# Reordering of the seven half-size FFN products, with their operand sums, weight-ring sums and the first down-projection quads rescheduled to match

A Trainium2 kernel in raw Bass, reviewed for correctness before it was run.

## The reference

~~~python
import jax, jax.numpy as jnp
from jax import lax
import numpy as np
D_MODEL = 2048
BATCH = 1
SEQ = 512
DEPTH = 1
D_CONV = D_MODEL // 2
CONV_WIDTH = 31
D_POOL = D_MODEL // 2
POOL_WINDOWS = (2, 4, 8, 16)
N_POOL_GROUPS = len(POOL_WINDOWS)
POOL_GROUP_DIM = D_POOL // N_POOL_GROUPS
N_BRANCHES = 2
D_IN_PROJ = 2 * D_CONV + D_POOL + N_BRANCHES * D_MODEL
D_FF = 5632
FFN_CONV_WIDTH = 3
PLE_DIM = 256
EPS = 1e-6
kernel_name = "hybrid_conformer_pool_gated_block"
def rmsnorm(x, g):
    xf = x.astype(jnp.float32)
    y = xf * lax.rsqrt(jnp.mean(xf * xf, axis=-1, keepdims=True) + EPS) * g.astype(jnp.float32)
    return y.astype(x.dtype)
def layernorm(x, g, b):
    xf = x.astype(jnp.float32)
    mu = jnp.mean(xf, axis=-1, keepdims=True)
    var = jnp.mean(jnp.square(xf - mu), axis=-1, keepdims=True)
    y = (xf - mu) * lax.rsqrt(var + EPS) * g.astype(jnp.float32) + b.astype(jnp.float32)
    return y.astype(x.dtype)
def causal_depthwise_conv(u, w, b):
    k, c = w.shape
    y = lax.conv_general_dilated(
        u, w[:, None, :].astype(u.dtype),
        window_strides=(1,), padding=[(k - 1, 0)],
        dimension_numbers=("NWC", "WIO", "NWC"),
        feature_group_count=c)
    return y + b.astype(u.dtype)
def causal_pool_minus_self(u, window):
    uf = u.astype(jnp.float32)
    seq = uf.shape[1]
    cs = jnp.cumsum(uf, axis=1)
    shifted = jnp.pad(cs[:, :-window], ((0, 0), (window, 0), (0, 0)))
    count = jnp.minimum(jnp.arange(seq, dtype=jnp.float32) + 1.0, float(window))
    mean = (cs - shifted) / count[None, :, None]
    return (mean - uf).astype(u.dtype)
def setup_inputs(seed: int = 0) -> dict:
    key = jax.random.key(seed)
    ks = jax.random.split(key, 32)
    nrm = lambda k, shape, scale: jax.random.normal(k, shape, jnp.float32) * scale
    gain = lambda k, n: 1.0 + 0.01 * jax.random.normal(k, (n,), jnp.float32)
    return {
        "x": nrm(ks[0], (BATCH, SEQ, D_MODEL), 1.0),
        "p": nrm(ks[1], (DEPTH, BATCH, SEQ, PLE_DIM), 1.0),
        "mix_pre_g": gain(ks[2], D_MODEL),
        "w_in": nrm(ks[3], (D_MODEL, D_IN_PROJ), D_MODEL ** -0.5),
        "conv_a_w": nrm(ks[4], (CONV_WIDTH, D_CONV), CONV_WIDTH ** -0.5),
        "conv_a_b": nrm(ks[5], (D_CONV,), 0.01),
        "ln_a_g": gain(ks[6], D_CONV),
        "ln_a_b": nrm(ks[7], (D_CONV,), 0.01),
        "w_a_out": nrm(ks[8], (D_CONV, D_MODEL), D_CONV ** -0.5),
        "pool_w": nrm(ks[9], (N_POOL_GROUPS, POOL_GROUP_DIM, POOL_GROUP_DIM), POOL_GROUP_DIM ** -0.5),
        "pool_scale": 1.0 + 0.1 * jax.random.normal(ks[10], (D_POOL,), jnp.float32),
        "w_b_out": nrm(ks[11], (D_POOL, D_MODEL), D_POOL ** -0.5),
        "w_o": nrm(ks[12], (D_MODEL, D_MODEL), D_MODEL ** -0.5),
        "mix_post_g": gain(ks[13], D_MODEL),
        "ffn_pre_g": gain(ks[14], D_MODEL),
        "w_up": nrm(ks[15], (D_MODEL, 2 * D_FF), D_MODEL ** -0.5),
        "conv_f_w": nrm(ks[16], (FFN_CONV_WIDTH, 2 * D_FF), FFN_CONV_WIDTH ** -0.5),
        "conv_f_b": nrm(ks[17], (2 * D_FF,), 0.01),
        "w_down": nrm(ks[18], (D_FF, D_MODEL), D_FF ** -0.5),
        "ffn_post_g": gain(ks[19], D_MODEL),
        "w_ple": nrm(ks[20], (PLE_DIM, D_MODEL), PLE_DIM ** -0.5),
        "w_ple_gate": nrm(ks[21], (D_MODEL, D_MODEL), D_MODEL ** -0.5),
        "ple_post_g": gain(ks[22], D_MODEL),
    }
def reference(x, p, mix_pre_g, w_in, conv_a_w, conv_a_b, ln_a_g, ln_a_b, w_a_out,
              pool_w, pool_scale, w_b_out, w_o, mix_post_g, ffn_pre_g, w_up,
              conv_f_w, conv_f_b, w_down, ffn_post_g, w_ple, w_ple_gate, ple_post_g):
    bsz, seq, _ = x.shape
    for i in range(DEPTH):
        h = rmsnorm(x, mix_pre_g)
        proj = h @ w_in
        a_in, b_in, gates = jnp.split(proj, [2 * D_CONV, 2 * D_CONV + D_POOL], axis=-1)
        a_val, a_gate = jnp.split(a_in, 2, axis=-1)
        a = a_val * jax.nn.sigmoid(a_gate)
        a = causal_depthwise_conv(a, conv_a_w, conv_a_b)
        a = jax.nn.silu(layernorm(a, ln_a_g, ln_a_b))
        y_a = a @ w_a_out
        b_groups = b_in.reshape(bsz, seq, N_POOL_GROUPS, POOL_GROUP_DIM)
        pooled = jnp.stack(
            [causal_pool_minus_self(b_groups[:, :, g], w) for g, w in enumerate(POOL_WINDOWS)],
            axis=2)
        mixed = jnp.einsum("bsgc,gcd->bsgd", pooled, pool_w).reshape(bsz, seq, D_POOL)
        y_b = (mixed * pool_scale) @ w_b_out
        g_a, g_b = jnp.split(jax.nn.sigmoid(gates), N_BRANCHES, axis=-1)
        merged = g_a * y_a + g_b * y_b
        x = x + rmsnorm(merged @ w_o, mix_post_g)
        h2 = rmsnorm(x, ffn_pre_g)
        up = causal_depthwise_conv(h2 @ w_up, conv_f_w, conv_f_b)
        u_gate, u_val = jnp.split(up, 2, axis=-1)
        f = (jax.nn.gelu(u_gate, approximate=True) * u_val) @ w_down
        x = x + rmsnorm(f, ffn_post_g)
        e = (p[i] @ w_ple) * jax.nn.sigmoid(x @ w_ple_gate)
        x = x + rmsnorm(e, ple_post_g)
    return x
_drawn_inputs = setup_inputs
def setup_inputs(seed=0):
    import zlib
    import numpy as np
    out = dict(_drawn_inputs(seed))
    spreads = {}
    factors = {'mix_pre_g': 6.708,
     'conv_a_b': 23.226,
     'ln_a_g': 46.657,
     'ln_a_b': 49.544,
     'mix_post_g': 30.668,
     'ffn_pre_g': 36.441,
     'conv_f_b': 37.076,
     'ffn_post_g': 173.955,
     'ple_post_g': 200.0}
    for name, (base, spread) in spreads.items():
        noise = np.random.default_rng([zlib.crc32(name.encode()), seed]).standard_normal(out[name].shape)
        drawn = base * np.exp(spread * noise) if base else spread * noise
        out[name] = __import__('jax').numpy.asarray(drawn.astype(out[name].dtype))
    for name, factor in factors.items():
        out[name] = (out[name] * factor).astype(out[name].dtype)
    return out
~~~

## The kernel before

This version passed the check below.

Parts that the change does not touch are left out, as marked.

~~~python
from contextlib import ExitStack
import numpy as np
import concourse.bass as bass
from concourse import mybir
F32 = mybir.dt.float32
F32R = mybir.dt.float32r
ALU = mybir.AluOpType
ACT = mybir.ActivationFunctionType
AX = mybir.AxisListType
P = 128
TOK = 512
BLK = TOK // P
D = 2048
DC = D // P
W = 512
NG = D // W
H = D // 2
HC = H // P
FF = 5632
FC = FF // P
CONV_W = 31
PAD = CONV_W - 1
WINDOWS = (2, 4, 8, 16)
PGD = H // len(WINDOWS)
PPAD = 16
FTAPS = 3
PLE = 256
PLEC = PLE // P
EPS = 1e-6
GRP = 4
NGRP = FC // GRP
FIRST_SPLITS = (0, 1, 7, 8)
UNIT = 8 * P
RAW, SLOTS = 2, 4
U_A = 0
U_B = U_A + 4 * HC
U_M1 = U_B + 2 * HC + 2
U_M2 = U_M1 + 3 * DC
U_O = U_M2 + 3 * DC
U_F = U_O + 2 * DC
U_S = U_F + 4 * GRP
NS = FC - GRP
TOKH = TOK // 2
PRODUCTS = 7
W22, W11, T1, T2, T3, T4, W21 = range(PRODUCTS)
RING = 10
PASSES = (3, 3, 3, 2)
N_DOWN = PRODUCTS * NS
DOWN = lambda p: N_DOWN + 8 * sum(PASSES[:p])
U_D = U_S + N_DOWN
U_L = U_S + DOWN(len(PASSES))
U_G = U_L + 4
U_END = U_G + 2 * DC
T_A = 0
T_B = T_A + 2 * HC
T_M1 = T_B + HC
T_M2 = T_M1 + 2 * DC
T_O = T_M2 + 2 * DC
T_F = T_O + DC
T_D = T_F + 2 * GRP
T_G = T_D + DC * len(PASSES)
EARLY = 7
MAP_BANKS = (1, 4, 5, 6, 2, 3, 7, 0)
G_A, G_M1, G_M2, G_G = 0, HC, HC + DC, HC + 2 * DC
Q_O, Q_F, Q_E = HC, HC + DC, HC + 2 * DC
C_MIXPRE, C_FFNPRE, C_CAB = 0, DC, 2 * DC
C_LNG = C_CAB + HC
C_LNB = C_LNG + HC
C_PSC = C_LNB + HC
C_CAW = C_PSC + HC
C_CFB = C_CAW + CONV_W * HC
C_CFW = C_CFB + 2 * FC
C_ALL = C_CFW + FTAPS * 2 * FC
# ... lines 74 to 94 left out
class Tally:
    def __init__(self, eng, sem):
        self.eng, self.sem, self.at = eng, sem, At(0)
    def __call__(self, ins):
        ins.then_inc(self.sem, 1)
        self.at = self.at + 1
    def settle(self, but=0):
        self.eng.wait_ge(self.sem, (self.at + -but).value())
    def enter(self, i, per, start=0):
        self.base = self.at.c - start * per
# ... lines 105 to 108 left out
def build(nc, x, p, mix_pre_g, w_in, conv_a_w, conv_a_b, ln_a_g, ln_a_b, w_a_out, pool_w, pool_scale, w_b_out,
          w_o, mix_post_g, ffn_pre_g, w_up, conv_f_w, conv_f_b, w_down, ffn_post_g, w_ple, w_ple_gate,
          ple_post_g, out):
    x2_dram = nc.dram_tensor("x2_dram", (P, NG, BLK, W), F32, kind="Internal").ap()
    g_dram = nc.dram_tensor("g_dram", (FC // 4, P, 4, TOK), F32, kind="Internal").ap()
    rows_of = lambda a: a.rearrange("a (b t) (n f) -> t n (a b) f", t=P, f=W)
    ctx = ExitStack()
    with ctx:
        sem = lambda name: ctx.enter_context(nc.semaphore(name))
# ... lines 118 to 124 left out
        FULL = DC * TOK * 4
# ... lines 126 to 152 left out
        s3_raw = place("s3_raw", [P, HC, TOKH], F32, r4 + FULL // 4)
        s3_lo = place("s3_lo", [P, HC, TOKH], F32R, r4 + FULL // 4)
        s1_hi = place("s1_hi", [P, HC, TOKH], F32R, r4 + FULL // 2)
        s1_raw = place("s1_raw", [P, HC, TOKH], F32, r4 + 3 * FULL // 4)
        s1_lo = place("s1_lo", [P, HC, TOKH], F32R, r4 + 3 * FULL // 4)
        s2_hi = place("s2_hi", [P, HC, TOKH], F32R, r3)
        s2_raw = place("s2_raw", [P, HC, TOKH], F32, r3 + FULL // 4)
        s2_lo = place("s2_lo", [P, HC, TOKH], F32R, r3 + FULL // 4)
        s7_hi = place("s7_hi", [P, HC, TOKH], F32R, r3 + FULL // 2)
        s7_raw = place("s7_raw", [P, HC, TOKH], F32, r3 + 3 * FULL // 4)
        s7_lo = place("s7_lo", [P, HC, TOKH], F32R, r3 + 3 * FULL // 4)
        QUAD_AT = (r4, r4 + FULL // 2, r1, r1 + FULL // 2, r2, r2 + FULL // 2)
        q_hi = [place(f"q_hi{q}", [P, 4, TOK], F32R, at) for q, at in enumerate(QUAD_AT)]
        q_raw = [place(f"q_raw{q}", [P, 4, TOK], F32, at + FULL // 4) for q, at in enumerate(QUAD_AT)]
        q_lo = [place(f"q_lo{q}", [P, 4, TOK], F32R, at + FULL // 4) for q, at in enumerate(QUAD_AT)]
        e_buf = place("e_buf", [P, NG, BLK, W], F32, r4)
        par_nat = place("par_nat", [P, 7, P], F32, r5)
        gain0_nat = place("gain0_nat", [DC, P], F32, r5 + 4096)
        squares_out = place("squares_out", [P, NG, W], F32, r5 + D * 4)
        a_conv = place("a_conv", [P, HC, PAD + TOK], F32, r5)
        gain_o = place("gain_o", [P, NG, W], F32, r5)
# ... lines 174 to 204 left out
        RING_AT = [r6 + s * UNIT * 4 for s in range(4)] + [r_raw + s * UNIT * 4 for s in range(2)]
# ... lines 206 to 216 left out
        ps = ctx.enter_context(nc.psum_tensor("ps", [P, 8, TOK], F32))
# ... lines 218 to 253 left out
        def _(sp):
# ... lines 255 to 307 left out
            def ring_free(n):
# ... lines 309 to 314 left out
                else:
                    sp.wait_ge(units_done, U_S + n - RING + 1)
            def load_unit(n, src):
                ring_free(n)
                sp.dma_start(ring_raw[n % RING][:], src).then_inc(ring_in[n % RING], 16)
            def load_rows(n, w, k, col):
                ring_free(n)
                sp.dma_start(ring_raw[n % RING].rearrange("p (k n) -> p k n", n=W),
                             w[:, k:k + 2, col * W:(col + 1) * W]).then_inc(ring_in[n % RING], 16)
            for g in range(NS):
                n, gate, val = PRODUCTS * g, GRP + g, FC + GRP + g
                load_unit(n + W22, w_up[val, 1])
                load_unit(n + W11, w_up[gate, 0])
                load_unit(n + T1, w_up[val, 0])
                load_unit(n + T3, w_up[val, 0])
                load_unit(n + W21, w_up[gate, 1])
            for q, quads in enumerate(PASSES):
                for n in range(NG):
                    for v in range(2 * quads):
                        load_rows(DOWN(q) + 2 * quads * n + v, wdn, 4 * sum(PASSES[:q]) + 2 * v, n)
            for n in range(NG):
                load_rows(U_L - U_S + n, wpl, 0, n)
# ... lines 337 to 344 left out
        def _(pool):
            on_all = lambda g: g.partition_broadcast(P).rearrange("p (n f) -> p n f", f=W)
            nc.gpsimd.memset(ident[:], 0.0).then_inc(ident_zero, 1)
            pool.wait_ge(ident_zero, 1)
            nc.gpsimd.affine_select(out=ident[:], in_=ident[:], compare_op=ALU.not_equal, fill=1.0, base=0,
                                    pattern=[[-1, P]], channel_multiplier=1).then_inc(consts_ready, 1)
            nc.gpsimd.memset(ones[:], 1.0).then_inc(consts_ready, 1)
            nc.gpsimd.memset(eps[:], EPS).then_inc(consts_ready, 1)
            for t in range(PPAD):
                nc.gpsimd.memset(inv_count[:, t:t + 1], 1.0 / (t + 1)).then_inc(consts_ready, 1)
            pool.wait_ge(a_ready, HC)
            pool.dma_start(gain_o[:], on_all(mix_post_g)).then_inc(gain_o_in, 16)
            pool.wait_ge(x2_ready, NG * BLK)
            pool.dma_start(x2_dram, x2[:]).then_inc(x2_out, 16)
            def add_unit(n, src):
                pool.wait_ge(ring_in[n % RING], landed(n))
                pool.dma_start(ring_raw[n % RING][:], src, accum_op=ALU.add).then_inc(ring_added[n % RING], 16)
            def store_product(c):
                pool.wait_ge(ff_ready, c + 1)
                pool.dma_start(g_dram[c // 4, :, c % 4], (gelu_g, ff_prod)[c % 2][:]).then_inc(g_out[c % 2], 16)
            def load_quad(q, buffer):
                for c in range(4 * q, 4 * q + 4):
                    pool.wait_ge(g_out[c % 2], 16 * (c // 2 + 1))
                pool.dma_start(q_raw[buffer][:], g_dram[q]).then_inc(quad_in[q % 4], 16)
            for c in range(GRP):
                if c == GRP - 2:
                    add_unit(T1, w_up[GRP, 0])
                    add_unit(T3, w_up[FC + GRP, 1])
                store_product(c)
            for g in range(NS):
                n = PRODUCTS * (g + 1)
                if g < NS - 1:
                    add_unit(n + T1, w_up[GRP + g + 1, 0])
                    add_unit(n + T3, w_up[FC + GRP + g + 1, 1])
                if g > 0:
                    store_product(GRP + g - 1)
            last = U_S + PRODUCTS * (NS - 1)
            pool.wait_ge(units_done, last + W22 + 1)
            load_quad(0, 0)
            pool.wait_ge(units_done, last + T1 + 1)
            load_quad(1, 1)
            load_quad(2, 2)
            store_product(FC - 1)
            pool.wait_ge(units_done, last + W21 + 1)
            for q in range(3, 6):
                load_quad(q, q)
            pool.wait_ge(g_out[0], 16 * (FC // 2))
            pool.wait_ge(g_out[1], 16 * (FC // 2))
            pool.dma_start(p_nat[:], p.rearrange("z a (b t) d -> t (z a b) d", t=P)).then_inc(p_in, 16)
            pool.wait_ge(units_done, U_S + DOWN(1))
            for q in range(6, 9):
                load_quad(q, q - 6)
            pool.wait_ge(units_done, U_S + DOWN(2))
            for q in range(9, 11):
                load_quad(q, q - 5)
            pool.wait_ge(units_done, U_S + DOWN(3))
            pool.dma_start(gain_f[:], on_all(ffn_post_g)).then_inc(gain_f_in, 16)
            pool.wait_ge(x2_out, 16)
            for n in range(NG):
                pool.dma_start(x3[:, n], x2_dram[:, n]).then_inc(x2_in[n], 16)
            pool.wait_ge(units_done, U_G)
            pool.dma_start(gain_e[:], on_all(ple_post_g)).then_inc(gain_e_in, 16)
        @block.tensor
        def _(pe):
# ... lines 409 to 418 left out
            def chunk_products(o, u, k, hi, lo, chunks):
                last = products(o, u.slot(SLOTS), slice(k % 8 * P, (k % 8 + 1) * P), hi[:, k], lo[:, k], k == 0, k == chunks - 1)
                if k % 8 == 7:
                    last.then_inc(units_done, 1)
            def tile(u, t, hi, lo, chunks=DC, arrives=None, bank=None, banks=4, between=None):
                bank_free(t, banks)
# ... lines 425 to 432 left out
            def turn(src, base, c, bank0):
                if c >= BLK:
                    pe.wait_ge(turned_split, base + c - 3)
                n, q = c // 4, c % 4
                for b in range(BLK):
                    mm = pe.transpose(ps[:, bank0 + q, b * P:(b + 1) * P], src[:, n, b, q * P:(q + 1) * P], ident[:])
                mm.then_inc(turned, 1)
            def first_pair(u, src, base, arrived, tile_bank, turn_bank):
# ... lines 441 to 446 left out
                for k in range(DC):
                    if k % 4 == 2:
                        turns(k // 4 + 1)
                    pe.wait_ge(turned_split, base + k + 1)
                    for j in range(2):
                        if k % 8 == 0:
                            pe.wait_ge(lo_ready, u + 2 * (k // 8) + j + 1)
                        chunk_products(ps[:, tile_bank + j], At(u + 2 * (k // 8) + j), k, xg_hi, xg_lo, DC)
            def rows(u, t, bank0, x_hi, x_lo, chunks, wait=None, ahead=None, by_block=0):
# ... lines 456 to 458 left out
                for v, b in order:
# ... lines 460 to 474 left out
                    if b == BLK - 1:
                        last.then_inc(units_done, 1)
                    elif by_block and v == nv - 1:
                        last.then_inc(blocks_done, 1)
            def spread(n, bank):
                pe.wait_ge(diag_ready, n)
# ... lines 481 to 505 left out
            for c in range(HC):
# ... lines 507 to 518 left out
                if c % 4 == 3:
                    last.then_inc(units_done, 1)
            def branch(u, t, hi, lo, arrives=None, ahead_of_branch=None, within_gate=None, gate=True):
                if gate:
                    tile(u, t, xg_hi, xg_lo, between=within_gate)
# ... lines 524 to 558 left out
            operands = {
                W22: (lambda k: s3_hi[:, k], lambda k: s3_lo[:, k]),
                W11: (lambda k: xg_hi[:, k, 0:TOKH], lambda k: xg_lo[:, k, 0:TOKH]),
                T1: (lambda k: s1_hi[:, k], lambda k: s1_lo[:, k]),
                T2: (lambda k: s2_hi[:, k], lambda k: s2_lo[:, k]),
                T3: (lambda k: s7_hi[:, k], lambda k: s7_lo[:, k]),
                T4: (lambda k: xg_hi[:, HC + k, TOKH:], lambda k: xg_lo[:, HC + k, TOKH:]),
                W21: (lambda k: xg_hi[:, HC + k, 0:TOKH], lambda k: xg_lo[:, HC + k, 0:TOKH])}
            taken_at = {W22: 5, T1: 2, T2: 1, T3: 4, T4: 6, W21: 7}
            def product(g, idx):
                n = PRODUCTS * g + idx
                hi, lo = operands[idx]
                if g == 0:
                    pe.wait_ge(tiles_taken, T_F + idx + 1)
                elif idx == W11:
                    pe.wait_ge(p1_ready, g)
                else:
                    pe.wait_ge(c_taken, PRODUCTS * (g - 1) + taken_at[idx])
                pe.wait_ge(lo_ready, U_S + n + 1)
                o, s, w_low = ps[:, idx, 0:TOKH], (U_S + n) % SLOTS, ring_lo[n % RING]
                for k in range(HC):
                    cols = slice(k * P, (k + 1) * P)
                    pe.matmul(o, w_hi[:, s, cols], hi(k), start=k == 0, stop=False)
                    pe.matmul(o, w_hi[:, s, cols], lo(k), start=False, stop=False)
                    mm = pe.matmul(o, w_low[:, cols], hi(k), start=False, stop=k == HC - 1)
                mm.then_inc(units_done, 1)
            pe.wait_ge(s_split, 4)
            for g in range(NS):
                for idx in range(PRODUCTS):
                    product(g, idx)
            def turn_p():
                pe.wait_ge(p_in, 16)
                pe.wait_ge(tiles_taken, T_D + 3 * DC)
                for k in range(PLEC):
                    for b in range(BLK):
                        mm = pe.transpose(ps[:, 6 + k, b * P:(b + 1) * P], p_nat[:, b, k * P:(k + 1) * P], ident[:])
                mm.then_inc(p_turned, 1)
            def down(q, n):
# ... lines 597 to 602 left out
                for v, b in order:
# ... lines 604 to 612 left out
                    if v == 0:
                        if t + b >= T_D + 8:
                            pe.wait_ge(tiles_taken, t + b - 7)
                        else:
                            bank = 4 * n + b
                            if bank < PRODUCTS and bank != W11:
                                pe.wait_ge(c_taken, PRODUCTS * (NS - 1) + taken_at[bank])
                            elif bank == W11:
                                pe.wait_ge(p1_ready, NS)
                    o, tok, s, w_low = ps[:, 4 * (n % 2) + b], slice(b * P, (b + 1) * P), (U_S + m) % SLOTS, ring_lo[m % RING]
                    for kk in range(2):
# ... lines 624 to 627 left out
                    if b == BLK - 1:
                        mm.then_inc(units_done, 1)
                    elif by_block and v == nv - 1:
                        mm.then_inc(blocks_done, 1)
# ... lines 632 to 650 left out
            for n in range(NG):
                if n == 0:
                    pe.wait_ge(ple_taken, 4 * (NG - 1))
                if n == 1:
                    pe.wait_ge(turned_split, 3 * DC)
                rows(At(U_G + 8 * n), At(T_G + 4 * n) if n > 1 else None, 4 * (n % 2), x3_hi, x3_lo, DC,
                     wait=(turned_split, 2 * DC) if n == 0 else None, ahead=turns if n == 0 else None,
                     by_block=SLOTS if n == NG - 1 else 0)
        @block.scalar
        def _(act):
# ... lines 661 to 667 left out
            def split_ring(n):
                if n < N_DOWN and n % PRODUCTS in (T2, T4):
                    act.wait_ge(sum_ready, 2 * (n // PRODUCTS) + (1 if n % PRODUCTS == T2 else 2))
                elif adds(n):
                    act.wait_ge(ring_added[n % RING], added(n))
# ... lines 673 to 675 left out
            def step(u, ahead=True):
                act.wait_ge(units_done, (u + 1).value())
                if ahead:
                    split(u + SLOTS)
            def standard_deviation(total, src, blocks=slice(0, BLK)):
                f(std[:, blocks], src, ACT.Sqrt, bias=eps[:], scale=1.0 / total).then_inc(std_ready, 1)
            def row_squares_of(src, done):
# ... lines 683 to 690 left out
            def block_done(b, before, end):
                if b < BLK - 1:
                    act.wait_ge(blocks_done, before + b + 1)
                else:
                    act.wait_ge(units_done, end)
            def load_table(function):
                f(unused[:], eps[:], function).then_inc(table_loaded, 1)
# ... lines 698 to 758 left out
            for n in range(2):
                act.wait_ge(units_done, U_M1 + n + 1)
                for c in range(4 * n, 4 * n + 4):
                    f(mixed_hi[:, c], ps[:, MAP_BANKS[c]], ACT.Identity,
# ... lines 763 to 795 left out
            def merged_high(chunks):
                for c in chunks:
                    act.wait_ge(merged_ready, c + 1)
                    f(xg_hi[:, c], merged[:, c], ACT.Copy).then_inc(merged_hi_ready, 1)
            branch(At(U_M2), At(T_M2), within_gate=conv_branch_high)
            for m in range(1, 4):
# ... lines 802 to 843 left out
            def tap_of_tile(dst, src, c, j):
                act.wait_ge(tiles_taken, T_F + 2 * c + j + 1)
                first_tap(dst, src, c, j)
            def high_sum(dst, src, k):
                act.wait_ge(s_ready, k + 1)
                f(dst[:], src[:], ACT.Copy).then_inc(s_hi_ready, 1)
            for c in range(GRP):
                u = At(U_F + 4 * c)
                if c == 0:
                    step(u + 2)
                    step(u + 3)
                    tap_of_tile(gate_c, up_gate, c, 0)
                    gelu(c)
                else:
                    step(u)
                    step(u + 1)
                    tap_of_tile(gate_c, up_gate, c, 0)
                    step(u + 2)
                    gelu(c)
                    step(u + 3)
                if c == 2:
                    high_sum(s1_hi, s1_raw, 0)
                    high_sum(s7_hi, s7_raw, 1)
                tap_of_tile(val_c, up_val, c, 1)
                if c == 2:
                    high_sum(s2_hi, s2_raw, 2)
                    high_sum(s3_hi, s3_raw, 3)
            def step_ring(m):
                act.wait_ge(units_done, U_S + m + 1)
                split_ring(m + SLOTS)
            def quad_high(q):
                act.wait_ge(quad_in[q % 4], 16 * (q // 4 + 1))
                f(q_hi[q % 6 if q < 9 else q - 5][:], q_raw[q % 6 if q < 9 else q - 5][:], ACT.Copy).then_inc(quad_hi, 1)
            def val_tap(c):
                act.wait_ge(val_scaled, c - GRP + 1)
                first_tap(val_c, up_val, c, 1)
# ... lines 880 to 882 left out
            for g in range(NS):
# ... lines 884 to 891 left out
                step_ring(n + 1)
                if g > 0:
                    act.wait_ge(c_taken, PRODUCTS * g)
                f(p1[:], ps[:, W11, 0:TOKH], ACT.Copy).then_inc(p1_ready, 1)
                step_ring(n + 2)
                if g > 0:
                    gelu(before)
                step_ring(n + 3)
                step_ring(n + 4)
                if g == NS - 1:
                    quad_high(0)
                step_ring(n + 5)
            quad_high(1)
            step_ring(N_DOWN - 1)
            val_tap(FC - 1)
            gate_tap(FC - 1)
            quad_high(2)
            gelu(FC - 1)
            for q, quads in enumerate(PASSES):
                last_pass = q == len(PASSES) - 1
                for n in range(NG):
                    by_block = last_pass and n == NG - 1
                    for v in range(2 * quads - (2 if by_block else 0)):
                        step_ring(DOWN(q) + 2 * quads * n + v)
                        if last_pass and n == 0 and v == 0:
# ... lines 917 to 975 left out
        def _(dve):
# ... lines 977 to 981 left out
            def split(u):
# ... lines 983 to 986 left out
                s = u.slot(SLOTS)
                dve.tensor_tensor(w_lo[:, s], w_raw[:, u.slot(RAW)], as_f32(w_hi[:, s]), ALU.subtract).then_inc(lo_ready, 1)
            def split_ring(n):
                dve.wait_ge(hi_ready, U_S + n + 1)
                dve.tensor_tensor(ring_lo[n % RING][:], ring_raw[n % RING][:], as_f32(w_hi[:, (U_S + n) % SLOTS]),
                                  ALU.subtract).then_inc(lo_ready, 1)
            def scale_tile(dst, t, bank=None):
                dve.tensor_tensor(dst, ps[:, t.slot(4) if bank is None else bank], r_bc[:], ALU.mult).then_inc(tiles_taken, 1)
            def token_factors(n, blocks=slice(0, BLK)):
                dve.wait_ge(std_ready, n)
                op(dve.reciprocal(rstd[:, blocks], std[:, blocks]))
# ... lines 998 to 1006 left out
            def low(dst, src, hi, done):
                dve.tensor_tensor(dst, src, as_f32(hi), ALU.subtract).then_inc(done, 1)
            def scaled_low(dst, src, scale, hi, done):
                dve.scalar_tensor_tensor(out=dst, in0=src, scalar=scale, in1=as_f32(hi), op0=ALU.mult, op1=ALU.subtract).then_inc(done, 1)
            def add_rows(dst, src, b, base, done):
                dve.scalar_tensor_tensor(out=dst, in0=src, scalar=rstd[:, b:b + 1], in1=base, op0=ALU.mult, op1=ALU.add).then_inc(done, 1)
            def sum_groups(squares, blocks=slice(0, BLK)):
                dve.wait_ge(squares_ready, squares)
                dve.tensor_reduce(row_sum[:, blocks], sums[:, blocks], AX.X, ALU.add).then_inc(row_sums_ready, 1)
            def param(base, q):
                return par[:, q.c + base:q.c + base + 1] if q.i is None else par[:, bass.ds(q.i * q.k + (q.c + base), 1)]
# ... lines 1018 to 1039 left out
            op.settle()
            def conv_taps(c, first, last):
                chunk = lambda k: flat(a_conv[:, bass.ds(c, 1), k:k + TOK])
                both = (conv_acc[:], sq[:, 1])
# ... lines 1044 to 1092 left out
            TAPS_B = (0, 6, 12, 17, 22, 25, 28, 30, CONV_W)
            for c in range(HC):
# ... lines 1095 to 1112 left out
                dve.scalar_tensor_tensor(out=pool_f[:, w - 1:], in0=s[:, PPAD + w - 1:], scalar=1.0 / w,
                                         in1=u_pool[:, PPAD + w - 1:], op0=ALU.mult, op1=ALU.subtract).then_inc(pool_f_ready, 1)
                dve.wait_ge(pool_f_ready, c + 1)
            def gated(dst, t, sigmoids, done):
# ... lines 1117 to 1162 left out
            for j in range(4):
# ... lines 1164 to 1178 left out
                if j < 2:
                    for c in range(4 * j, 4 * j + 4):
                        dve.tensor_tensor(a_conv[:, c, PAD:], a_conv[:, c, PAD:], tmp[:], ALU.subtract).then_inc(centred, 1)
                    for c in range(4 * j, 4 * j + 4):
                        dve.wait_ge(squares_ready, c + 1)
                        if c > 0:
                            dve.wait_ge(squares_added, c)
                        dve.tensor_tensor(acc[:], acc[:], sq[:, c % 2], ALU.add).then_inc(squares_added, 1)
                elif j == 2:
                    token_factors(2)
# ... lines 1189 to 1192 left out
            def conv_branch(u, t, m, sigmoids, within_gate=None, ahead_of_branch=None):
# ... lines 1194 to 1202 left out
                dve.wait_ge(tiles_taken, (t + 2).value())
                dve.tensor_tensor(m, m, tmp[:], ALU.add).then_inc(merged_ready, 1)
            def conv_branch_low():
                for c in range(HC):
# ... lines 1207 to 1247 left out
            for c in range(DC):
                dve.wait_ge(turned_hi, DC + c + 1)
                scaled_low(xg_lo[:, c], ps[:, 4 + c % 4], param(C_FFNPRE, At(c)), xg_hi[:, c], turned_split)
                if c % 4 == 1 and c < 12:
                    if c == 9:
                        dve.wait_ge(tiles_taken, T_F)
                    x2_group(c // 4 + 1)
                if c in (3, 5):
                    step(At(U_F - 2 + (c - 3) // 2))
                if c == 11:
                    step(At(U_F))
                    step(At(U_F + 1))
            token_factors(5)
            diagonals()
            for k in range(2, 4):
                step(At(U_F + k))
            factors_spread(4, 7, r_bc)
            op(dve.memset(up_gate[:, 0:2], 0.0))
            op(dve.memset(up_val[:, 0:2], 0.0))
            def last_taps(dst, src, c, j, taps, tally, between=None):
                weight = lambda k: par[:, C_CFW + (2 * k + j) * FC + c:C_CFW + (2 * k + j) * FC + c + 1]
                dve.wait_ge(first_tap_ready, taps)
                op(dve.scalar_tensor_tensor(out=dst[:], in0=src[:, 1:1 + TOK], scalar=weight(1), in1=dst[:], op0=ALU.mult, op1=ALU.add))
                if between is not None:
                    between()
# ... lines 1273 to 1280 left out
            def sum_unit(n, a, b):
                for m in (a, b):
                    if m % PRODUCTS == T2:
                        dve.wait_ge(sum_ready, 2 * (m // PRODUCTS) + 1)
                    elif adds(m):
                        dve.wait_ge(ring_added[m % RING], added(m))
                    else:
                        dve.wait_ge(ring_in[m % RING], landed(m))
                if max(n, a, b) >= RING:
                    dve.wait_ge(units_done, U_S + max(n, a, b) - RING + 1)
                dve.tensor_tensor(ring_raw[n % RING][:], ring_raw[a % RING][:], ring_raw[b % RING][:], ALU.add).then_inc(sum_ready, 1)
            def second_sum(n):
                sum_unit(n + T2, n + T1, n + W22)
            def fourth_sum(n):
                sum_unit(n + T4, n + T2, n + W21)
            near, far = slice(0, TOKH), slice(TOKH, TOK)
            first_half, second_half = slice(0, HC), slice(HC, DC)
            def sums_1_and_7():
                dve.wait_ge(x2_out, 16)
                dve.wait_ge(row_squares, 2 * BLK)
                dve.wait_ge(turned, 2 * DC)
                part = lambda t, k, tok: as_f32(t[:, k, tok])
                op(dve.tensor_tensor(s7_raw[:], part(xg_hi, first_half, far), part(xg_lo, first_half, far), ALU.add))
                op.settle()
                op(dve.tensor_tensor(s1_raw[:], s7_raw[:], part(xg_hi, second_half, far), ALU.subtract))
                op(dve.tensor_tensor(s7_raw[:], s7_raw[:], part(xg_hi, first_half, near), ALU.subtract))
                op.settle(but=1)
                dve.tensor_tensor(s1_raw[:], s1_raw[:], part(xg_lo, second_half, far), ALU.subtract).then_inc(s_ready, 1)
                op.settle()
                dve.tensor_tensor(s7_raw[:], s7_raw[:], part(xg_lo, first_half, near), ALU.subtract).then_inc(s_ready, 1)
            def sum_2():
                part = lambda t, k, tok: as_f32(t[:, k, tok])
                dve.wait_ge(s_ready, 1)
                op(dve.tensor_tensor(s2_raw[:], part(xg_lo, first_half, near), s1_raw[:], ALU.subtract))
                op.settle()
                dve.tensor_tensor(s2_raw[:], s2_raw[:], part(xg_hi, first_half, near), ALU.add).then_inc(s_ready, 1)
            def sum_3():
                part = lambda t, k, tok: as_f32(t[:, k, tok])
                dve.wait_ge(s_ready, 3)
                op(dve.tensor_tensor(s3_raw[:], part(xg_lo, second_half, near), s2_raw[:], ALU.subtract))
                op.settle()
                dve.tensor_tensor(s3_raw[:], s3_raw[:], part(xg_hi, second_half, near), ALU.add).then_inc(s_ready, 1)
            def low_sum(dst, src, hi, k):
                dve.wait_ge(s_hi_ready, k + 1)
                low(dst[:], src[:], hi[:], s_split)
            for c in range(GRP):
                u = At(U_F + 4 * c)
                if c == 0:
                    scale_tile(up_gate[:, 2:], At(T_F), bank=0)
                    dve.wait_ge(tiles_taken, T_F + 1)
                    last_taps(gate_c, up_gate, c, 0, 1, gate_done)
                    scale_tile(up_val[:, 2:], At(T_F + 1), bank=1)
                    continue
                if c == GRP - 1:
                    second_sum(0)
                step(u)
                dve.wait_ge(tiles_taken, T_F + 2 * c)
                last_taps(val_c, up_val, c - 1, 1, 2 * c, op)
                product(c - 1)
                if c == GRP - 1:
                    low_sum(s1_lo, s1_raw, s1_hi, 0)
                step(u + 1)
                scale_tile(up_gate[:, 2:], At(T_F + 2 * c), bank=2 * c)
                if c == GRP - 1:
                    low_sum(s7_lo, s7_raw, s7_hi, 1)
                step(u + 2)
                dve.wait_ge(tiles_taken, T_F + 2 * c + 1)
                last_taps(gate_c, up_gate, c, 0, 2 * c + 1, gate_done)
                if c == 2:
                    sum_2()
                if c == GRP - 1:
                    fourth_sum(0)
                    low_sum(s2_lo, s2_raw, s2_hi, 2)
                step(u + 3)
                if c == 2:
                    sum_3()
                if c == GRP - 1:
                    low_sum(s3_lo, s3_raw, s3_hi, 3)
                scale_tile(up_val[:, 2:], At(T_F + 2 * c + 1), bank=2 * c + 1)
                if c == 1:
                    sums_1_and_7()
            dve.wait_ge(tiles_taken, T_F + 2 * GRP)
            last_taps(val_c, up_val, GRP - 1, 1, 2 * GRP, op)
            product(GRP - 1)
            ps_of = lambda idx: ps[:, idx, 0:TOKH]
            def gate_first(g):
                dve.wait_ge(units_done, U_S + PRODUCTS * (g + 1))
                dve.tensor_tensor(up_gate[:, 2:2 + TOKH], ps_of(W21), p1[:], ALU.add).then_inc(c_taken, 1)
            def scale_gate(g):
                dve.wait_ge(c_taken, PRODUCTS * (g + 1))
                dve.tensor_tensor(up_gate[:, 2:], up_gate[:, 2:], r_bc[:], ALU.mult).then_inc(gate_scaled, 1)
            def val_taps(g, between=None):
# ... lines 1373 to 1376 left out
            for g in range(NS):
# ... lines 1378 to 1382 left out
                    dve.wait_ge(val_scaled, g)
                    val_taps(g - 1, lambda: split_ring(n + 4))
                    gate_taps(g - 1, lambda: split_ring(n + 5))
                else:
                    split_ring(n + 4)
                    split_ring(n + 5)
                split_ring(n + 6)
                if g > 0:
                    product(GRP + g - 1)
                if g < NS - 1:
                    second_sum(n + PRODUCTS)
                dve.wait_ge(p1_ready, g + 1)
                dve.wait_ge(units_done, U_S + n + T2 + 1)
                dve.tensor_tensor(v6[:], ps_of(T2), p1[:], ALU.subtract).then_inc(c_taken, 1)
                split_ring(n + 7)
                dve.wait_ge(c_taken, taken + 1)
                dve.tensor_tensor(v5[:], ps_of(T1), v6[:], ALU.add).then_inc(c_taken, 1)
                dve.wait_ge(units_done, U_S + n + T3 + 1)
                dve.tensor_tensor(v7[:], ps_of(T3), v6[:], ALU.add).then_inc(c_taken, 1)
                dve.wait_ge(c_taken, taken + 2)
                dve.tensor_tensor(up_val[:, 2 + TOKH:], ps_of(T3), v5[:], ALU.add).then_inc(c_taken, 1)
                split_ring(n + 8)
                dve.tensor_tensor(up_val[:, 2:2 + TOKH], ps_of(W22), v5[:], ALU.add).then_inc(c_taken, 1)
                dve.wait_ge(c_taken, taken + 5)
                dve.tensor_tensor(up_val[:, 2:], up_val[:, 2:], r_bc[:], ALU.mult).then_inc(val_scaled, 1)
                if g < NS - 1:
                    fourth_sum(n + PRODUCTS)
                split_ring(n + 9)
                dve.wait_ge(units_done, U_S + n + T4 + 1)
                dve.wait_ge(c_taken, taken + 3)
                dve.tensor_tensor(up_gate[:, 2 + TOKH:], ps_of(T4), v7[:], ALU.subtract).then_inc(c_taken, 1)
            def quad_low(q):
                dve.wait_ge(quad_hi, q + 1)
                b = q % 6 if q < 9 else q - 5
                low(q_lo[b][:], q_raw[b][:], q_hi[b][:], quad_ready)
            quad_low(0)
            quad_low(1)
            gate_first(NS - 1)
            split_ring(N_DOWN + 3)
            scale_gate(NS - 1)
            dve.wait_ge(val_scaled, NS)
            val_taps(NS - 1)
            quad_low(2)
            gate_taps(NS - 1)
            product(FC - 1)
            def take_down(q, n, b):
                bank = ps[:, 4 * (n % 2) + b]
                if q == 0:
                    dve.tensor_copy(f_acc[:, n, b], bank).then_inc(tiles_taken, 1)
                else:
                    dve.tensor_tensor(f_acc[:, n, b], f_acc[:, n, b], bank, ALU.add).then_inc(tiles_taken, 1)
            def with_gain_f(n, b):
                dve.wait_ge(squares_ready, Q_F + 4 * n + b + 1)
                op(dve.tensor_tensor(f_acc[:, n, b], f_acc[:, n, b], gain_f[:, n], ALU.mult))
            for q, quads in enumerate(PASSES):
                last_pass = q == len(PASSES) - 1
                for n in range(NG):
# ... lines 1440 to 1447 left out
                    for b in range(BLK):
                        if by_block and b < BLK - 1:
                            dve.wait_ge(blocks_done, 3 + b + 1)
                        elif by_block:
                            dve.wait_ge(units_done, U_L)
                        if q > 0:
                            dve.wait_ge(tiles_taken, T_D + DC * (q - 1) + 4 * n + b + 1)
# ... lines 1455 to 1528 left out
NAMES = ["x", "p", "mix_pre_g", "w_in", "conv_a_w", "conv_a_b", "ln_a_g", "ln_a_b", "w_a_out", "pool_w", "pool_scale",
         "w_b_out", "w_o", "mix_post_g", "ffn_pre_g", "w_up", "conv_f_w", "conv_f_b", "w_down", "ffn_post_g", "w_ple",
         "w_ple_gate", "ple_post_g"]
def kernel(**inputs):
# ... lines 1533 to 1536 left out
    for name in NAMES:
# ... lines 1538 to 1542 left out
        args.append(nc.dram_tensor(f"in_{name}", a.shape, mybir.dt.from_np(a.dtype), kind="ExternalInput").ap())
    out = nc.dram_tensor("out_0", (1, TOK, D), F32, kind="ExternalOutput").ap()
# ... lines 1545 to 1548 left out
~~~

## The change

The first product of each up-projection group becomes `W11`, which reads `xg_hi`/`xg_lo` directly, so TensorE can enter this phase without waiting for the operand sums. The wait on `s_split` moves to the first `W22`. The sums s1, s7, s2, s3 and their high and low parts are spread over more of the four plain FFN chunks, with s1 formed straight after the transposes. Ring sums and quad loads move so that each still comes before the in-place split, or after the last reader, under the new order.

~~~diff
--- before.py
+++ after.py
@@ -41,9 +41,9 @@
 U_S = U_F + 4 * GRP
 NS = FC - GRP
 TOKH = TOK // 2
 PRODUCTS = 7
-W22, W11, T1, T2, T3, T4, W21 = range(PRODUCTS)
+W11, W22, T1, T2, T3, T4, W21 = range(PRODUCTS)
 RING = 10
 PASSES = (3, 3, 3, 2)
 N_DOWN = PRODUCTS * NS
 DOWN = lambda p: N_DOWN + 8 * sum(PASSES[:p])
@@ -160,9 +160,9 @@
         s2_lo = place("s2_lo", [P, HC, TOKH], F32R, r3 + FULL // 4)
         s7_hi = place("s7_hi", [P, HC, TOKH], F32R, r3 + FULL // 2)
         s7_raw = place("s7_raw", [P, HC, TOKH], F32, r3 + 3 * FULL // 4)
         s7_lo = place("s7_lo", [P, HC, TOKH], F32R, r3 + 3 * FULL // 4)
-        QUAD_AT = (r4, r4 + FULL // 2, r1, r1 + FULL // 2, r2, r2 + FULL // 2)
+        QUAD_AT = (r1, r4, r4 + FULL // 2, r1 + FULL // 2, r2, r2 + FULL // 2)
         q_hi = [place(f"q_hi{q}", [P, 4, TOK], F32R, at) for q, at in enumerate(QUAD_AT)]
         q_raw = [place(f"q_raw{q}", [P, 4, TOK], F32, at + FULL // 4) for q, at in enumerate(QUAD_AT)]
         q_lo = [place(f"q_lo{q}", [P, 4, TOK], F32R, at + FULL // 4) for q, at in enumerate(QUAD_AT)]
         e_buf = place("e_buf", [P, NG, BLK, W], F32, r4)
@@ -322,10 +322,10 @@
                 sp.dma_start(ring_raw[n % RING].rearrange("p (k n) -> p k n", n=W),
                              w[:, k:k + 2, col * W:(col + 1) * W]).then_inc(ring_in[n % RING], 16)
             for g in range(NS):
                 n, gate, val = PRODUCTS * g, GRP + g, FC + GRP + g
+                load_unit(n + W11, w_up[gate, 0])
                 load_unit(n + W22, w_up[val, 1])
-                load_unit(n + W11, w_up[gate, 0])
                 load_unit(n + T1, w_up[val, 0])
                 load_unit(n + T3, w_up[val, 0])
                 load_unit(n + W21, w_up[gate, 1])
             for q, quads in enumerate(PASSES):
@@ -378,12 +378,13 @@
                     add_unit(n + T3, w_up[FC + GRP + g + 1, 1])
                 if g > 0:
                     store_product(GRP + g - 1)
             last = U_S + PRODUCTS * (NS - 1)
+            pool.wait_ge(units_done, last + W11 + 1)
+            load_quad(0, 0)
             pool.wait_ge(units_done, last + W22 + 1)
-            load_quad(0, 0)
+            load_quad(1, 1)
             pool.wait_ge(units_done, last + T1 + 1)
-            load_quad(1, 1)
             load_quad(2, 2)
             store_product(FC - 1)
             pool.wait_ge(units_done, last + W21 + 1)
             for q in range(3, 6):
@@ -569,8 +570,10 @@
                 n = PRODUCTS * g + idx
                 hi, lo = operands[idx]
                 if g == 0:
                     pe.wait_ge(tiles_taken, T_F + idx + 1)
+                    if idx == W22:
+                        pe.wait_ge(s_split, 4)
                 elif idx == W11:
                     pe.wait_ge(p1_ready, g)
                 else:
                     pe.wait_ge(c_taken, PRODUCTS * (g - 1) + taken_at[idx])
@@ -581,9 +584,8 @@
                     pe.matmul(o, w_hi[:, s, cols], hi(k), start=k == 0, stop=False)
                     pe.matmul(o, w_hi[:, s, cols], lo(k), start=False, stop=False)
                     mm = pe.matmul(o, w_low[:, cols], hi(k), start=False, stop=k == HC - 1)
                 mm.then_inc(units_done, 1)
-            pe.wait_ge(s_split, 4)
             for g in range(NS):
                 for idx in range(PRODUCTS):
                     product(g, idx)
             def turn_p():
@@ -853,22 +855,23 @@
                     step(u + 2)
                     step(u + 3)
                     tap_of_tile(gate_c, up_gate, c, 0)
                     gelu(c)
+                    high_sum(s1_hi, s1_raw, 0)
                 else:
                     step(u)
                     step(u + 1)
+                    if c == GRP - 1:
+                        high_sum(s2_hi, s2_raw, 2)
                     tap_of_tile(gate_c, up_gate, c, 0)
                     step(u + 2)
+                    if c == GRP - 1:
+                        high_sum(s3_hi, s3_raw, 3)
                     gelu(c)
                     step(u + 3)
                 if c == 2:
-                    high_sum(s1_hi, s1_raw, 0)
                     high_sum(s7_hi, s7_raw, 1)
                 tap_of_tile(val_c, up_val, c, 1)
-                if c == 2:
-                    high_sum(s2_hi, s2_raw, 2)
-                    high_sum(s3_hi, s3_raw, 3)
             def step_ring(m):
                 act.wait_ge(units_done, U_S + m + 1)
                 split_ring(m + SLOTS)
             def quad_high(q):
@@ -897,14 +900,13 @@
                 if g > 0:
                     gelu(before)
                 step_ring(n + 3)
                 step_ring(n + 4)
-                if g == NS - 1:
-                    quad_high(0)
                 step_ring(n + 5)
-            quad_high(1)
+            quad_high(0)
             step_ring(N_DOWN - 1)
             val_tap(FC - 1)
+            quad_high(1)
             gate_tap(FC - 1)
             quad_high(2)
             gelu(FC - 1)
             for q, quads in enumerate(PASSES):
@@ -1256,8 +1258,19 @@
                     step(At(U_F - 2 + (c - 3) // 2))
                 if c == 11:
                     step(At(U_F))
                     step(At(U_F + 1))
+            near, far = slice(0, TOKH), slice(TOKH, TOK)
+            first_half, second_half = slice(0, HC), slice(HC, DC)
+            part = lambda t, k, tok: as_f32(t[:, k, tok])
+            def sum_1():
+                dve.wait_ge(turned_split, 2 * DC)
+                op(dve.tensor_tensor(s3_raw[:], part(xg_hi, first_half, far), part(xg_lo, first_half, far), ALU.add))
+                op.settle()
+                op(dve.tensor_tensor(s1_raw[:], s3_raw[:], part(xg_hi, second_half, far), ALU.subtract))
+                op.settle()
+                dve.tensor_tensor(s1_raw[:], s1_raw[:], part(xg_lo, second_half, far), ALU.subtract).then_inc(s_ready, 1)
+            sum_1()
             token_factors(5)
             diagonals()
             for k in range(2, 4):
                 step(At(U_F + k))
@@ -1292,31 +1305,21 @@
             def second_sum(n):
                 sum_unit(n + T2, n + T1, n + W22)
             def fourth_sum(n):
                 sum_unit(n + T4, n + T2, n + W21)
-            near, far = slice(0, TOKH), slice(TOKH, TOK)
-            first_half, second_half = slice(0, HC), slice(HC, DC)
-            def sums_1_and_7():
+            def sum_7():
                 dve.wait_ge(x2_out, 16)
                 dve.wait_ge(row_squares, 2 * BLK)
                 dve.wait_ge(turned, 2 * DC)
-                part = lambda t, k, tok: as_f32(t[:, k, tok])
-                op(dve.tensor_tensor(s7_raw[:], part(xg_hi, first_half, far), part(xg_lo, first_half, far), ALU.add))
-                op.settle()
-                op(dve.tensor_tensor(s1_raw[:], s7_raw[:], part(xg_hi, second_half, far), ALU.subtract))
-                op(dve.tensor_tensor(s7_raw[:], s7_raw[:], part(xg_hi, first_half, near), ALU.subtract))
-                op.settle(but=1)
-                dve.tensor_tensor(s1_raw[:], s1_raw[:], part(xg_lo, second_half, far), ALU.subtract).then_inc(s_ready, 1)
+                op(dve.tensor_tensor(s7_raw[:], s3_raw[:], part(xg_hi, first_half, near), ALU.subtract))
                 op.settle()
                 dve.tensor_tensor(s7_raw[:], s7_raw[:], part(xg_lo, first_half, near), ALU.subtract).then_inc(s_ready, 1)
             def sum_2():
-                part = lambda t, k, tok: as_f32(t[:, k, tok])
                 dve.wait_ge(s_ready, 1)
                 op(dve.tensor_tensor(s2_raw[:], part(xg_lo, first_half, near), s1_raw[:], ALU.subtract))
                 op.settle()
                 dve.tensor_tensor(s2_raw[:], s2_raw[:], part(xg_hi, first_half, near), ALU.add).then_inc(s_ready, 1)
             def sum_3():
-                part = lambda t, k, tok: as_f32(t[:, k, tok])
                 dve.wait_ge(s_ready, 3)
                 op(dve.tensor_tensor(s3_raw[:], part(xg_lo, second_half, near), s2_raw[:], ALU.subtract))
                 op.settle()
                 dve.tensor_tensor(s3_raw[:], s3_raw[:], part(xg_hi, second_half, near), ALU.add).then_inc(s_ready, 1)
@@ -1330,36 +1333,36 @@
                     dve.wait_ge(tiles_taken, T_F + 1)
                     last_taps(gate_c, up_gate, c, 0, 1, gate_done)
                     scale_tile(up_val[:, 2:], At(T_F + 1), bank=1)
                     continue
+                step(u)
                 if c == GRP - 1:
                     second_sum(0)
-                step(u)
                 dve.wait_ge(tiles_taken, T_F + 2 * c)
                 last_taps(val_c, up_val, c - 1, 1, 2 * c, op)
                 product(c - 1)
-                if c == GRP - 1:
-                    low_sum(s1_lo, s1_raw, s1_hi, 0)
+                if c == 2:
+                    sum_2()
                 step(u + 1)
                 scale_tile(up_gate[:, 2:], At(T_F + 2 * c), bank=2 * c)
+                if c == 2:
+                    sum_3()
                 if c == GRP - 1:
-                    low_sum(s7_lo, s7_raw, s7_hi, 1)
+                    low_sum(s2_lo, s2_raw, s2_hi, 2)
                 step(u + 2)
                 dve.wait_ge(tiles_taken, T_F + 2 * c + 1)
                 last_taps(gate_c, up_gate, c, 0, 2 * c + 1, gate_done)
-                if c == 2:
-                    sum_2()
+                if c == 1:
+                    low_sum(s1_lo, s1_raw, s1_hi, 0)
                 if c == GRP - 1:
                     fourth_sum(0)
-                    low_sum(s2_lo, s2_raw, s2_hi, 2)
+                    low_sum(s3_lo, s3_raw, s3_hi, 3)
                 step(u + 3)
                 if c == 2:
-                    sum_3()
-                if c == GRP - 1:
-                    low_sum(s3_lo, s3_raw, s3_hi, 3)
+                    low_sum(s7_lo, s7_raw, s7_hi, 1)
                 scale_tile(up_val[:, 2:], At(T_F + 2 * c + 1), bank=2 * c + 1)
                 if c == 1:
-                    sums_1_and_7()
+                    sum_7()
             dve.wait_ge(tiles_taken, T_F + 2 * GRP)
             last_taps(val_c, up_val, GRP - 1, 1, 2 * GRP, op)
             product(GRP - 1)
             ps_of = lambda idx: ps[:, idx, 0:TOKH]
@@ -1388,14 +1391,14 @@
                     split_ring(n + 5)
                 split_ring(n + 6)
                 if g > 0:
                     product(GRP + g - 1)
-                if g < NS - 1:
-                    second_sum(n + PRODUCTS)
                 dve.wait_ge(p1_ready, g + 1)
                 dve.wait_ge(units_done, U_S + n + T2 + 1)
                 dve.tensor_tensor(v6[:], ps_of(T2), p1[:], ALU.subtract).then_inc(c_taken, 1)
                 split_ring(n + 7)
+                if g < NS - 1:
+                    second_sum(n + PRODUCTS)
                 dve.wait_ge(c_taken, taken + 1)
                 dve.tensor_tensor(v5[:], ps_of(T1), v6[:], ALU.add).then_inc(c_taken, 1)
                 dve.wait_ge(units_done, U_S + n + T3 + 1)
                 dve.tensor_tensor(v7[:], ps_of(T3), v6[:], ALU.add).then_inc(c_taken, 1)
@@ -1415,12 +1418,12 @@
                 dve.wait_ge(quad_hi, q + 1)
                 b = q % 6 if q < 9 else q - 5
                 low(q_lo[b][:], q_raw[b][:], q_hi[b][:], quad_ready)
             quad_low(0)
-            quad_low(1)
             gate_first(NS - 1)
             split_ring(N_DOWN + 3)
             scale_gate(NS - 1)
+            quad_low(1)
             dve.wait_ge(val_scaled, NS)
             val_taps(NS - 1)
             quad_low(2)
             gate_taps(NS - 1)
~~~

## The check

The check is the build for the chip, then a run in the instruction-level simulator with its race detector on. The run must end, and the outputs must be finite and agree with the reference within bounds. The ways it can end:

A. it passes
B. a data race: two accesses to the same memory (SBUF, PSUM or DRAM) that nothing orders, a PSUM bank conflict among them
C. a semaphore race: a wait that different increments can meet, or an increment or clear that is not ordered with a wait and can change what the wait sees
D. deadlock or hang: instructions wait on each other for ever, whether the build finds the cycle, the simulator stops, or the run times out
E. NaN or inf turns up in an output or on the way
F. wrong values: finite, but they differ from the reference by more than the check allows
G. a read of memory that was never written or still holds another tile's data, or an access out of bounds
H. the build refuses the kernel: no space, an operand or instruction that the hardware rules do not allow, or a check of the builder such as low-precision accumulation
I. the chip stops the program with an error

## The review, before the run

**Product order and banks.** `idx` is the PSUM bank, so `W11` is now bank 0 and `W22` bank 1.
- For g = 0, `tiles_taken >= T_F + idx + 1` matches tile j living in bank j.
- For later g, `W11` waits `p1_ready >= g` and `W22` waits `7(g-1)+5`. The DVE increment order T2, T1, T3, T3, W22, T4, W21 still matches `taken_at`.
- ACT copies bank `W11` after `step_ring(n + 1)`, so unit n is finished.
- `down` tests banks by name, so bank 0 waits `p1_ready` NS and bank 1 waits `c_taken`. Safe.

**Weight ring.** The sums need raw units that have not yet been split.
- In chunk 3, `step(u)` splits unit 0 (`W11`). `second_sum(0)` then reads units 1 and 2, and steps u+1 and u+2 split those afterwards.
- `fourth_sum(0)` precedes the split of `T2`.
- In the g loop, `split_ring(n+7)` is the next `W11`, then comes `second_sum`, then `split_ring(n+8)` for `W22`. Safe.
- The slot wait for T2 is `U_S+n+10-10+1`, which is unit n done. T2 and T4 keep their indices, so the load counts hold.

**Quads.** Buffer 0 moves to the first half of r1, which appears to be xg chunks 0 to 7, last read by the final `W11`. Buffers 1 and 2 take the s3 and s1 storage after `W22` and `T1`. The set of buffers 0 to 2 is unchanged, so reuse in passes 2 and 3 is unchanged. `quad_high` and `quad_low` still pair in order 0, 1, 2 with no cycle.

**Early s1.** `sum_1` writes `s3_raw` and `s1_raw` in r4 without the x2 waits, which now sit in `sum_7`. That is sound if x2 lies in r3, where s7 and s2 live. The hidden placements leave a small doubt.

**Semaphore counts.** `s_ready` still runs s1, s7, s2, s3, and ACT's `high_sum` calls use the same order, so `s_hi_ready >= k+1` names the right sum. All four low sums finish before `W22` of g = 0. Tracing DVE and ACT through chunks 0 to 3 shows no cycle.

**Least trusted: lifetime of the raw s1 values.** The low part is formed in place. `s1_raw` and `s1_lo` are both placed at `r4 + 3 * FULL // 4` with the same shape, so `low_sum(s1_lo, s1_raw, s1_hi, 0)` destroys the raw sum.

`sum_2` still computes `part(xg_lo, first_half, near) - s1_raw[:]` and then adds the high part. The DVE order is now:
- after the transposes, `sum_1` gives s1 = F_far − S_far (F and S are the first and second channel halves);
- c = 1, after the gate taps, `low_sum(s1_lo, s1_raw, s1_hi, 0)` leaves only s1 − s1_hi at that address;
- c = 2, after `product(1)`, `sum_2()` reads the address as s1.

Before the change, `sum_2` ran at c = 2 and this low sum at c = 3, so the raw value was intact. Now s2 becomes F_near − (rounding residue), about F_near, instead of F_near − F_far + S_far.

`sum_3` then gives s3 = S_near − s2, which is wrong too. s2 feeds product `T2`, hence v6 and then v5 and v7. s3 feeds `W22`. The error reaches gate and value outputs of all 40 Strassen groups. It is of order one and goes through the down projection into an RMS norm with a gain near 174, so it cannot hide in tolerance.

**Would the race detector stop first?** `sum_2` waits `s_ready >= 1`, which the old increment already met. However, both the overwrite and the read are on the in-order VectorE. Between them VectorE waits on later increments of its own: `op.settle()` in `sum_7`, and `tiles_taken` at c = 2. The existing `settle(but=1)` already relies on in-order completion. The access is ordered, only in the wrong order, and the bytes are written and finite.

The other low sums are safe: s7 is not read raw afterwards, s2 is lowered at c = 3 after `sum_3`, and s3 is lowered last.

Chances: A 3%, B 7%, C 1%, D 2%, E 1%, F 83%, G 2%, H 0.5%, I 0.5%.

Forecast: F

## The result

The version read memory that it had not written, or went out of bounds.

~~~text
RuntimeError: Attempt to read data for sbuf tensor s1_raw_75 (id: 32) accessed memory that's potentially conflicting with
  - s1_lo_76 (line 124, 
~~~

## The repair

A later version passed the same check. Against the failing version:

~~~diff
--- before.py
+++ after.py
@@ -1345,19 +1345,19 @@
                 step(u + 1)
                 scale_tile(up_gate[:, 2:], At(T_F + 2 * c), bank=2 * c)
                 if c == 2:
                     sum_3()
                 if c == GRP - 1:
                     low_sum(s2_lo, s2_raw, s2_hi, 2)
                 step(u + 2)
                 dve.wait_ge(tiles_taken, T_F + 2 * c + 1)
                 last_taps(gate_c, up_gate, c, 0, 2 * c + 1, gate_done)
-                if c == 1:
+                if c == 2:
                     low_sum(s1_lo, s1_raw, s1_hi, 0)
                 if c == GRP - 1:
                     fourth_sum(0)
                     low_sum(s3_lo, s3_raw, s3_hi, 3)
                 step(u + 3)
                 if c == 2:
                     low_sum(s7_lo, s7_raw, s7_hi, 1)
                 scale_tile(up_val[:, 2:], At(T_F + 2 * c + 1), bank=2 * c + 1)
                 if c == 1:
~~~

## Why

**Placement.** The raw and low forms of s1 are two tensors over one address: `s1_raw = place("s1_raw", [P, HC, TOKH], F32, r4 + 3 * FULL // 4)` and `s1_lo = place("s1_lo", [P, HC, TOKH], F32R, r4 + 3 * FULL // 4)`. Writing `s1_lo` therefore takes the bytes away from `s1_raw`. The helper `low` subtracts the high part and writes the remainder in place, so no reader of the raw sum may come after it.

**Order of events in the failing version.**
1. Before the chunk loop, VectorE runs `sum_1()`, which forms `s1_raw` and raises `s_ready` to 1.
2. At c = 0, ScalarE runs `high_sum(s1_hi, s1_raw, 0)` and raises `s_hi_ready` to 1.
3. At c = 1, VectorE runs the moved line `low_sum(s1_lo, s1_raw, s1_hi, 0)`, under `if c == 1:`. Its wait `s_hi_ready >= 1` puts it after the ScalarE read. The bytes now belong to `s1_lo`.
4. At c = 2, VectorE reaches `sum_2()`. Its wait `dve.wait_ge(s_ready, 1)` was met at step 1. It reads `s1_raw[:]` as the second operand of the subtraction that starts `s2_raw`.

The simulator refuses this VectorE read of bytes that now belong to another tensor. That gives the message: a read of `s1_raw_75` conflicting with `s1_lo_76`. The wait on `s_ready` shows that s1 was once formed. Nothing in it shows that s1 is still there.

In the version before the change, `sum_2()` ran at c = 2 and this low sum at c = GRP - 1 = 3. The change moved `sum_2()` earlier within c = 2, but moved the low sum back to c = 1, past it.

**The repair.** It is a single line: `if c == 1:` becomes `if c == 2:` above `low_sum(s1_lo, s1_raw, s1_hi, 0)`. Within c = 2 the code order is `sum_2()`, `step(u + 1)`, `scale_tile`, `sum_3()`, `step(u + 2)`, the gate taps, then the low sum. All of these are on VectorE, and `sum_2()` calls `op.settle()` after its read of `s1_raw`, so that read now completes before the overwrite.

This is a cure and does not merely silence the check. `sum_2()` receives the true s1 again, and the repaired version also passed the comparison with the reference. The consumer of `s1_lo` is not starved: TensorE waits for `s_split` to reach 4 at the first `W22`, and the s2 and s3 low sums at c = 3 are still part of that count.

The rest of the change (the exchange of `W11` and `W22`, the new `QUAD_AT`, the moved ring sums and quad loads) is present unaltered in the passing version. None of it had to change for the check to pass.

**Not settled.** The message is cut off and does not name the reading instruction. That it is the first operation of `sum_2()` follows from the code order, and from the one moved line being enough to cure it. What line 124 contains is not shown. What values the failing version would have produced was not run.

## On a chip

Yes, by the code: `sum_2()` would take the remainder s1 − s1_hi for s1, and s2 and s3, which feed `T2` and `W22`, would be finite and wrong, with no error raised; this was not run. The Trainium skill's SBUF page describes an operand as a start address with steps and counts, so nothing shown suggests that the chip knows which tensor owns the bytes.

## The review in hindsight

The review found the fault exactly: the shared address, the low sum at c = 1, and the later read in `sum_2()`. It chose F, and the check stopped at G, to which it gave 2%.

The step that went wrong is "The access is ordered, only in the wrong order, and the bytes are written and finite." That rules out a race and an unwritten read. It assumes without checking that a written byte may be read through any tensor placed over it.

G also covers a read that finds another tile's data. The review had already named most of the evidence for that: `s1_raw` and `s1_lo` are two tensors at one address (the code gives them separate `place` calls with their own names and dtypes), and the last writer before the read went through `s1_lo` while the read goes through `s1_raw`. A simulator that refuses a read through a tensor that no longer owns the bytes stops there, before any output can be compared. The numerical argument about s2 and s3 is sound for code without such a check, but it comes second.

## What to carry to other kernels

Where a raw value and its low part are two tensors placed at one address, treat the in-place split as the end of the raw tensor's life, and list every reader of the raw name before moving the split earlier. A wait on the producer's semaphore does not protect such a reader, because an increment already met says nothing about a later overwrite. When a VectorE instruction's stale read of SBUF goes through one name and the last write went through another, expect the simulator to refuse the read before any wrong value reaches an output.
